# A change to a kernel

A Trainium2 kernel in Tile for eight cores. Each change is traced through the code before it is run; then its result is given, and at the end why.

## The inputs

From the reference program:

~~~python
D_MODEL = 1024
BATCH = 1
SEQ = 256
DEPTH = 2
GRID_W = 64
CTX_LEN = 256
CHUNK = 128
Q_BLOCK = 128
ROPE_THETA = 10000.0
EPS = 1e-6
A_GROUPS = 4
A_GROUP_DIM = 128
A_WIDTH = A_GROUPS * A_GROUP_DIM
B_HEADS = 4
B_KV_HEADS = 2
B_HEAD_DIM = 128
B_Q_WIDTH = B_HEADS * B_HEAD_DIM
B_KV_WIDTH = B_KV_HEADS * B_HEAD_DIM
AB_IN_WIDTH = 2 * A_WIDTH + B_Q_WIDTH + 2 * B_KV_WIDTH
AB_OUT_WIDTH = A_WIDTH + B_Q_WIDTH
C_HEADS = 8
C_Q_RANK = 384
C_KV_RANK = 256
C_NOPE = 128
C_ROPE = 64
C_V = 128
D_FF = 2816
N_EXPERTS = 8
TOP_K = 2
D_FF_EXPERT = 3584
kernel_name = 'hybrid_gmlp_gqa_mla_moe_diffusion_trunk'
~~~

The reference program's inputs, by name, type and shape, before any split over the cores:

~~~text
x: bfloat16 [1, 256, 1024]
c: bfloat16 [1, 1024]
ctx: bfloat16 [1, 256, 1024]
c_ctx: bfloat16 [1024]
ada_w: bfloat16 [2, 1024, 6144]
ada_b: bfloat16 [2, 6144]
g_pre_mix: bfloat16 [2, 1024]
g_post_mix: bfloat16 [2, 1024]
g_pre_ffn: bfloat16 [2, 1024]
g_post_ffn: bfloat16 [2, 1024]
ab_w_in: bfloat16 [1, 1024, 2048]
a_norm_g: bfloat16 [1, 512]
a_ws: bfloat16 [1, 4, 128, 128]
a_bs: bfloat16 [1, 4, 128]
b_qnorm_g: bfloat16 [1, 128]
b_knorm_g: bfloat16 [1, 128]
ab_w_out: bfloat16 [1, 1024, 1024]
ffn_w_in: bfloat16 [1, 1024, 5632]
ffn_w_out: bfloat16 [1, 2816, 1024]
mla_w_dq: bfloat16 [1, 1024, 384]
mla_qnorm_g: bfloat16 [1, 384]
mla_w_uq: bfloat16 [1, 384, 1536]
mla_w_dkv: bfloat16 [1, 1024, 320]
mla_kvnorm_g: bfloat16 [1, 256]
mla_w_ukv: bfloat16 [1, 256, 2048]
mla_w_o: bfloat16 [1, 1024, 1024]
moe_router: bfloat16 [1, 1024, 8]
moe_w_in: bfloat16 [1, 8, 1024, 7168]
moe_w_out: bfloat16 [1, 8, 3584, 1024]
~~~

## The kernel

This version passes the check below. Parts that the changes do not touch are left out, as marked.

~~~python
import numpy as np
import concourse.bass as bass
import concourse.tile as tile
from concourse import mybir
ACT = mybir.ActivationFunctionType
ALU = mybir.AluOpType
AX = mybir.AxisListType
F16, BF, F32 = mybir.dt.float16, mybir.dt.bfloat16, mybir.dt.float32
G = [list(range(8))]
EPS = 1e-6
ALL8 = ("core_a", "core_b", "hbm")
def input_shard_spec():
    return {
        "ada_w": (None, None, ALL8),
        "ada_b": (None, ALL8),
        "ffn_w_out": (None, ALL8, None),
        "mla_w_uq": (None, None, ALL8),
        "mla_w_ukv": (None, None, ALL8),
        "moe_w_in": (None, ALL8, None, None),
        "moe_w_out": (None, ALL8, None, None),
    }
def _rope(rot_dim):
    row = np.repeat(np.arange(4, dtype=np.float32), 64)
    col = np.tile(np.arange(64, dtype=np.float32), 4)
    nf = rot_dim // 4
    inv = (np.float32(10000.0) ** (-np.arange(nf, dtype=np.float32) / np.float32(nf))).astype(np.float32)
    ang = np.stack([row[:, None] * inv, col[:, None] * inv], axis=1)
    ang = np.broadcast_to(ang[:, :, None, :], (256, 2, 2, nf)).reshape(256, rot_dim)
    return np.cos(ang).astype(np.float32), np.sin(ang).astype(np.float32)
def kernel(tc, ins, outs):
    nc = tc.nc
    V, S, P, T = nc.vector, nc.scalar, nc.gpsimd, nc.tensor
    dma = nc.sync.dma_start
    out = outs[0]
    consts = np.zeros((128, 512), np.float32)
    consts[:, 0:128] = np.eye(128)
    consts[:, 128:256] = np.triu(np.ones((128, 128)), 1)
    consts[:, 256:384] = np.arange(128)[None, :]
    consts[:, 384:512] = 1.0
    cos_b, sin_b = _rope(128)
    sgn = np.ones((2, 2, 32), np.float32)
    sgn[:, 0] = -1
    rtab = np.concatenate([cos_b, sin_b * sgn.reshape(1, 128)], axis=1)
    cos_c, sin_c = _rope(64)
    pos = np.array([s * 128 + r * 16 + i for r in range(8) for s in range(2) for i in range(16)])
    ctab = np.stack([cos_c[pos].T, sin_c[pos].T], axis=1)
    c_dram = nc.inline_tensor(consts, name="c_consts")
    r_dram = nc.inline_tensor(np.ascontiguousarray(rtab), name="c_rtab")
    m_dram = nc.inline_tensor(np.ascontiguousarray(ctab), name="c_ctab")
    e_dram = nc.inline_tensor(np.eye(8, dtype=np.float32), name="c_eye8")
    pid = nc.sync.partition_id()
    s_ = pid % 2
    o_ = 1 - s_
    g_ = pid // 2
    kv_ = pid // 4
    POOL_BYTES = 202 * 1024
    LNEXP, GELU, SILU = "natural_log_exp_and_others", "gelu_apprx_tanh_and_others", "silu_and_others"
    last_fn = [None]
    NOSYNC = mybir.DependencyInfo(mybir.DependencyClass.NoSync, mybir.DependencyReason.DATA)
    def behind(x):
        if last_fn[0] is not None:
            tc.add_manual_dep(x.ins, last_fn[0], NOSYNC, reason="act order")
        last_fn[0] = x.ins.name
        return x
    def load_set(name):
        tc.keep_in_program_order(behind(S.preload_act_table_set(name)))
    def fn(*a, **k):
        return behind(S.activation(*a, **k))
    load_set(LNEXP)
    with (
        tc.sbuf_pool(name="big", bufs=1) as big,
        tc.psum_pool(name="ps", bufs=8) as pp,
        tc.sbuf_pool(name="tmp", bufs=1) as tmp,
    ):
        live = []
        ph_ = [0]
        pending = []
        def phase(n):
            ph_[0] = n
            while pending and pending[0][0] <= n:
                pending.pop(0)[1]()
        def later(n, dst, src):
            pending.append((n, lambda: dma(out=dst, in_=src)))
        def t_(shape, dt, name, a=None, e=None):
            a = ph_[0] if a is None else a
            e = a + 1 if e is None else e
            n = 1
            for d in shape[1:]:
                n *= d
            n = (n * (4 if dt == F32 else 2) + 63) // 64 * 64
            off = 0
            for o, m in sorted((o, m) for o, m, x, y in live if x <= e and a <= y):
                if o - off >= n:
                    break
                off = max(off, o + m)
            assert off + n <= POOL_BYTES, (name, off + n, a, e)
            live.append((off, n, a, e))
            return big.tile(shape, dt, name=name, offset=off)
        def bank(dt=F32, cols=None):
            return pp.tile([128, cols or (512 if dt == F32 else 1024)], dt, name="bank", tag="b")
        def exch(dst, src, pat, stream, kind):
            with tc.collective(replica_groups=G, shared_outs=[dst[:]], sems=1, stream=stream) as cc:
                (r,) = cc.sems
                inc = cc.remote_dma_broadcast_einops(dst[:], src[:], remote_sem=r, **{kind: pat})
                cc.wait_inc(r, inc, acquire=[dst[:]])
        ada = [t_([128, 8, 768], BF, "ada0", 0, 1), t_([128, 8, 768], BF, "ada1", 0, 5)]
        xt = t_([128, 4, 1024], BF, "xt", 0, 0)
# ... lines 108 to 116 left out
        wdkv = t_([128, 8, 320], BF, "wdkv", 2, 6)
        wo = t_([128, 8, 1024], BF, "wo", 5, 7)
        wuq = t_([128, 3, 192], BF, "wuq", 2, 6)
        wukv = t_([128, 2, 256], BF, "wukv", 2, 6)
        cc2 = t_([128, 2, 8], BF, "cc2")
        dma(out=cc2[:, 0, :], in_=ins["c"][0].rearrange("(p k) -> p k", k=8))
        dma(out=cc2[:, 1, :], in_=ins["c_ctx"].rearrange("(p k) -> p k", k=8))
        ada_src = [ins["ada_w"][l].rearrange("(p k) n -> p k n", k=8) for l in range(2)]
        for q in range(4):
            dma(out=ada[0][:, 2 * q:2 * q + 2, :], in_=ada_src[0][:, 2 * q:2 * q + 2, :])
        cst = t_([128, 512], F32, "cst", 0, 9)
        dma(out=cst[:], in_=c_dram[:, :])
        vecs = t_([128, 128], BF, "vecs", 0, 0)
        P.memset(vecs[:], 0.0)
        for n, nm in enumerate(("g_pre_mix", "g_post_mix", "g_pre_ffn", "g_post_ffn")):
            P.dma_start(out=vecs[16 * n:16 * n + 16, :], in_=ins[nm].rearrange("l (t p) -> (l t) p", p=128))
        P.dma_start(out=vecs[64:76, :], in_=ins["ada_b"].rearrange("l (t p) -> (l t) p", p=128))
        P.dma_start(out=vecs[76:79, :], in_=ins["mla_qnorm_g"].rearrange("l (t p) -> (l t) p", p=128))
        P.dma_start(out=vecs[79:81, :], in_=ins["mla_kvnorm_g"].rearrange("l (t p) -> (l t) p", p=128))
        xl, xc = ins["x"][0], ins["ctx"][0]
        for n, (src, h) in enumerate(((xl, s_), (xc, s_), (xl, o_), (xc, o_))):
            dma(out=xt[:, n, :], in_=src[bass.ds(h * 128, 128), :])
        xo = t_([64, 1024], BF, "xo")
        for n in range(4):
            src = xl if n < 2 else xc
            dma(out=xo[16 * n:16 * n + 16, :], in_=src[bass.ds(pid * 16 + (n % 2) * 128, 16), :])
        wab = ins["ab_w_in"][0].rearrange("(k p) n -> p k n", p=128)
        for n, off in enumerate((1024 + g_ * 128, 1536 + kv_ * 128, 1792 + kv_ * 128, 512 + g_ * 128, g_ * 128)):
            dma(out=wmix[:, :, n * 128:(n + 1) * 128], in_=wab[:, :, bass.ds(off, 128)])
        rt = t_([128, 2, 256], F32, "rt", 0, 1)
        dma(out=rt[:, 0, :], in_=r_dram[bass.ds(s_ * 128, 128), :])
        dma(out=rt[:, 1, :], in_=r_dram[bass.ds(o_ * 128, 128), :])
        gb = t_([128, 3, 128], BF, "gb", 0, 2)
        dma(out=gb[:, 0, :], in_=ins["b_qnorm_g"][0].partition_broadcast(128))
        dma(out=gb[:, 1, :], in_=ins["b_knorm_g"][0].partition_broadcast(128))
        dma(out=gb[:, 2, :], in_=ins["a_norm_g"][0][bass.ds(g_ * 128, 128)].partition_broadcast(128))
        wsr = t_([128, 128], BF, "wsr", 0, 0)
        dma(out=wsr[:], in_=ins["a_ws"][0][bass.ds(g_, 1), :, :].rearrange("a i j -> (a i) j"))
        bsr = t_([1, 128], BF, "bsr", 0, 2)
        dma(out=bsr[:], in_=ins["a_bs"][0][bass.ds(g_, 1), :])
        ct = t_([64, 2, 256], F32, "ct", 0, 6)
        dma(out=ct[:], in_=m_dram[:, :, :])
        cto = t_([64, 2, 32], F32, "cto", 0, 6)
        dma(out=cto[:], in_=m_dram[:, :, bass.ds(pid * 32, 32)])
        sel = t_([128, 8], F32, "sel", 0, 8)
        dma(out=sel[:], in_=e_dram[bass.ds(pid, 1), :].rearrange("a b -> (a b)").partition_broadcast(128))
        wo_src = ins["ab_w_out"][0].rearrange("(k p) n -> p k n", p=128)
        for q in range(4):
            dma(out=wout[:, 2 * q:2 * q + 2, :], in_=wo_src[:, 2 * q:2 * q + 2, :])
        fsrc = ins["ffn_w_in"][0].rearrange("(k p) n -> p k n", p=128)
        for h in range(2):
            for q in range(2):
                dma(out=fwi[:, 4 * q:4 * q + 4, h, :], in_=fsrc[:, 4 * q:4 * q + 4, bass.ds(pid * 352 + h * 2816, 352)])
        dma(out=fwo[:, 0:2, :], in_=ins["ffn_w_out"][0][0:256, :].rearrange("(k p) n -> p k n", p=128))
        dma(out=fwo[0:96, 2, :], in_=ins["ffn_w_out"][0][256:352, :])
        for q in range(4):
            dma(out=ada[1][:, 2 * q:2 * q + 2, :], in_=ada_src[1][:, 2 * q:2 * q + 2, :])
        rtr = t_([128, 8, 8], BF, "rtr", 0, 7)
        dma(out=rtr[:], in_=ins["moe_router"][0].rearrange("(k p) n -> p k n", p=128))
        later(2, wdkv[:], ins["mla_w_dkv"][0].rearrange("(k p) n -> p k n", p=128))
        later(2, wdq[:], ins["mla_w_dq"][0].rearrange("(k p) n -> p k n", p=128))
        later(2, wuq[:], ins["mla_w_uq"][0].rearrange("(k p) n -> p k n", p=128))
        later(2, wukv[:], ins["mla_w_ukv"][0].rearrange("(k p) n -> p k n", p=128))
        mwi = {}
        mis = ins["moe_w_in"][0, 0].rearrange("(k p) n -> p k n", p=128)
        wos = ins["mla_w_o"][0].rearrange("(k p) n -> p k n", p=128)
        for n, q in enumerate((0, 2, 1, 3)):
            a_ = (2, 2, 4, 5)[n]
            if n == 3:
                for h in range(4):
                    later(5, wo[:, 2 * h:2 * h + 2, :], wos[:, 2 * h:2 * h + 2, :])
            for k in range(8):
                t = t_([128, 1792], BF, "mwi%d_%d" % (q, k), a_, 8.3 if n < 2 else 8.6)
                mwi[q, k] = t
                later(a_, t[:], mis[:, k, q * 1792:(q + 1) * 1792])
        mwo = []
        mos = ins["moe_w_out"][0, 0].rearrange("(f p) n -> p f n", p=128)
        for q in range(14):
            a_ = 7 if q < 2 else 8 if q < 7 else 8.5
            t = t_([128, 2, 1024], BF, "mwo%d" % q, a_, 8.8)
            mwo.append(t)
            later(a_, t[:], mos[:, 2 * q:2 * q + 2, :])
        id32, ut, iota, on32 = cst[:, 0:128], cst[:, 128:256], cst[:, 256:384], cst[:, 384:512]
        idb = t_([128, 128], BF, "idb", 0, 9)
        idh = t_([128, 128], F16, "idh", 0, 9)
        onb = t_([128, 128], BF, "onb", 0, 9)
        utb = t_([128, 128], BF, "utb", 0, 9)
        V.tensor_copy(idb[:], id32)
        V.tensor_copy(idh[:], id32)
        V.tensor_copy(onb[:], on32)
        V.tensor_copy(utb[:], ut)
        epst = t_([128, 1], F32, "epst", 0, 9)
        V.memset(epst[:], EPS)
        def bc(ap, n):
            return ap.unsqueeze(len(ap.shape)).to_broadcast(list(ap.shape) + [n])
        def bcm(ap, n):
            return ap.unsqueeze(1).to_broadcast([ap.shape[0], n] + list(ap.shape[1:]))
        def rstd_of(dst, src, n):
            fn(dst, src, ACT.Ln, bias=epst[0:dst.shape[0], :], scale=1.0 / n)
            fn(dst, dst, ACT.Exp, scale=-0.5)
        cf = t_([128, 2, 8], F32, "cf")
        ce = t_([128, 2, 8], F32, "ce")
        V.tensor_copy(cf[:], cc2[:])
        fn(ce[:], cf[:], ACT.Exp, scale=-1.0)
        V.tensor_scalar(ce[:], ce[:], 1.0, None, ALU.add)
        V.reciprocal(ce[:], ce[:])
        V.tensor_tensor(ce[:], cf[:], ce[:], ALU.mult)
        act = t_([128, 8, 4], F16, "act", 0, 5)
        ce_v = ce[:].rearrange("p l k -> p k l")
        V.tensor_copy(act[:, :, 0:2], ce_v)
        V.tensor_tensor(act[:, :, 2:4], ce_v, act[:, :, 0:2], ALU.subtract)
        pv = bank(BF)
        T.transpose(pv[:, 0:128], vecs[:], idb[:])
        vT = t_([128, 128], F32, "vT", 0, 9)
        V.tensor_copy(vT[:], pv[:, 0:128])
        mall, A1, A2, GG1, GG2 = [], [], [], [], []
        def ada_stage(l):
            pa = bank()
            for k in range(8):
# ... lines 236 to 269 left out
        for k in range(8):
            sq = tmp.tile([128, 512], BF, name="sq", bufs=2)
# ... lines 272 to 286 left out
        CG = t_([128, 6, 128], F32, "CG", 0, 2)
        SG = t_([128, 3, 128], F32, "SG", 0, 2)
# ... lines 289 to 321 left out
        QK = t_([128, 6, 128], F32, "QK", e=2)
# ... lines 323 to 358 left out
        S.copy(kT[:].rearrange("p a b -> p (a b)"), pk[:])
        def softmax(ps, n, scale, tag):
            mx = t_([128, 1], F32, "mx" + tag)
            sm = t_([128, 1], F32, "sm" + tag)
            pf = t_([128, n], F32, "pf" + tag, e=ph_[0])
            ph = t_([128, n], F16, "ph" + tag, e=ph_[0])
            V.tensor_reduce(mx[:], ps, AX.X, ALU.max)
            V.tensor_scalar(mx[:], mx[:], -scale, None, ALU.mult)
            fn(pf[:], ps, ACT.Exp, bias=mx[:], scale=scale, accum_out=sm[:])
            V.reciprocal(sm[:], sm[:])
            V.tensor_scalar(ph[:], pf[:], sm[:], None, ALU.mult)
            return ph
        def pv_of(ph, n, vtiles, dst):
            pt = bank(F16)
            nb = n // 128
            for b in range(nb):
                T.transpose(pt[:, b * 128:(b + 1) * 128], ph[:, b * 128:(b + 1) * 128], idh[:])
            pT = tmp.tile([128, 512], F16, name="pT", bufs=2)
            V.tensor_copy(pT[:, 0:n], pt[:, 0:n])
            for b in range(nb):
                T.matmul(dst, lhsT=vtiles[b], rhs=pT[:, b * 128:(b + 1) * 128], start=(b == 0), stop=(b == nb - 1), skip_group_check=True)
# ... lines 380 to 406 left out
        def post(py, nt, nl, xr, gg, a2, b2, tag, last=False):
            nn = 8 * nt
            sq = tmp.tile([128, 512], BF, name="sq", bufs=2)
            S.activation(sq[:, 0:nn], py[:, 0:nn], ACT.Square)
            ps = bank()
            for k in range(8):
                T.matmul(ps[:, 0:nt], lhsT=onb[:], rhs=sq[:, k * nt:(k + 1) * nt], start=(k == 0), stop=(k == 7))
            r = t_([128, nt], F32, "r" + tag)
            rstd_of(r[:], ps[:, 0:nt], 1024)
            y = t_([128, 8, nt], F32, "y" + tag)
            V.tensor_tensor(y[:], py[:, 0:nn].rearrange("p (k t) -> p k t", t=nt), bcm(r[:], 8), ALU.mult)
            tl = nt // nl
            def v16(ap):
                return ap.rearrange("p k (l t) -> p (k l) t", t=tl)
            def cv(ap):
                return bc(ap[:, :, 0:nl].rearrange("p k l -> p (k l)") if nl == 2 else ap[:, :, 0], tl)
            V.tensor_tensor(v16(y[:]), v16(y[:]), cv(gg), ALU.mult)
            V.tensor_tensor(xr, xr, y[:], ALU.add)
            if last:
                return None
            sq = tmp.tile([128, 512], BF, name="sq", bufs=2)
            S.activation(sq[:, 0:nn].rearrange("p (k t) -> p k t", t=nt), xr, ACT.Square)
            ps = bank()
            for k in range(8):
                T.matmul(ps[:, 0:nt], lhsT=onb[:], rhs=sq[:, k * nt:(k + 1) * nt], start=(k == 0), stop=(k == 7))
            r2 = t_([128, nt], F32, "r2" + tag)
            rstd_of(r2[:], ps[:, 0:nt], 1024)
            V.tensor_tensor(y[:], xr, bcm(r2[:], 8), ALU.mult)
            V.tensor_tensor(v16(y[:]), v16(y[:]), cv(a2), ALU.mult)
            return y, v16(y[:]), cv(b2), v16
        py = bank()
# ... lines 438 to 453 left out
        for k in range(8):
            for m in range(3):
                for h, pb in ((0, pg), (1, pu2)):
                    T.matmul(pb[m][0:msz[m], :], lhsT=fwi[:, k, h, m * 128:m * 128 + msz[m]], rhs=fv[:, :, k, :], start=(k == 0), stop=(k == 7))
        hid = t_([128, 3, 512], F16, "hid")
        def swiglu(dst, g, u, n, w):
            e = tmp.tile([128, 512], F32, name="sge", bufs=2)
            fn(e[0:n, 0:w], g, ACT.Silu)
            V.tensor_tensor(dst, e[0:n, 0:w], u, ALU.mult)
        for m in range(3):
            swiglu(hid[0:msz[m], m, :], pg[m][0:msz[m], :], pu2[m][0:msz[m], :], msz[m], 512)
        ysrc = t_([128, 8, 8, 64], F16, "ysrc")
        for dt in range(8):
            pb = bank()
            for m in range(3):
                T.matmul(pb[:], lhsT=fwo[0:msz[m], m, dt * 128:(dt + 1) * 128], rhs=hid[0:msz[m], m, :], start=(m == 0), stop=(m == 2))
            (S.copy if dt % 2 else V.tensor_copy)(ysrc[:, :, dt, :], pb[:].rearrange("p (s t) -> p s t", t=64))
        load_set(LNEXP)
        phase(5)
        yr = t_([128, 8, 512], F16, "yr")
        exch(yr, ysrc[:].rearrange("p s k t -> p s (k t)"), "R p S f -> S p R f", "a2a2", "rearrange")
        py = bank()
        for r in range(8):
            T.matmul(py[:], lhsT=idh[:], rhs=yr[:, r, :], start=(r == 0), stop=(r == 7))
        ada_stage(1)
        y, yv, bv, v16 = post(py, 64, 2, xres[:], GG2[0], A1[1], mall[1][0], "p1")
        h1 = t_([128, 8, 64], F16, "h1")
        V.tensor_tensor(v16(h1[:]), yv, bv, ALU.add)
        phase(6)
        wrk = t_([128, 8, 64], BF, "wrk", 4, 6)
        wrq = t_([128, 3, 64], BF, "wrq", 4, 6)
        for (dstw, srcw, K) in ((wrk, wdkv[:, :, 256:320], 8), (wrq, wuq[:, :, 128:192], 3)):
            dv = dstw[:].rearrange("p k (a b f) -> p k a b f", a=2, b=2)
            sv_ = srcw.rearrange("p k (a b f) -> p k a b f", a=2, b=2)
            for a in range(2):
                P.tensor_scalar(dv[:, :, a, 0, :], sv_[:, :, a, 1, :], -1.0, None, ALU.mult)
                P.tensor_copy(dv[:, :, a, 1, :], sv_[:, :, a, 0, :])
        pc = bank()
        first = [True]
        def mm(dst, lhsT, rhs, stop):
            T.matmul(dst, lhsT=lhsT, rhs=rhs, start=first[0], stop=stop, skip_group_check=True)
            first[0] = False
        for j in range(2):
            for k in range(8):
# ... lines 498 to 502 left out
        for k in range(8):
            T.matmul(pr[0:64, 0:64], lhsT=wdkv[:, k, 256:320], rhs=h1[:, k, :], start=(k == 0), stop=(k == 7), skip_group_check=True)
        for k in range(8):
            T.matmul(pr[0:64, 64:96], lhsT=wrk[:, k, :], rhs=h1[:, k, 0:32], start=False, stop=(k == 7), skip_group_check=True)
        sc = t_([128, 224], BF, "sc")
        S.activation(sc[:], pc[:, 0:224], ACT.Square)
        pn = bank()
        for j in range(2):
            T.matmul(pn[:, 0:64], lhsT=onb[:], rhs=sc[:, j * 64:(j + 1) * 64], start=(j == 0), stop=False, skip_group_check=True)
        for j in range(3):
            T.matmul(pn[:, 64:96], lhsT=onb[:], rhs=sc[:, 128 + j * 32:160 + j * 32], start=False, stop=(j == 2), skip_group_check=True)
        rn = t_([128, 96], F32, "rn")
        rstd_of(rn[:, 0:64], pn[:, 0:64], 256)
# ... lines 516 to 555 left out
        vv = t_([128, 4, 128], F16, "vv")
        S.copy(vv[:].rearrange("p a b -> p (a b)"), pvv[:])
        SC1 = 192.0 ** -0.5
        os_ = t_([128, 256], F16, "os")
        for qt in range(2):
            psc = bank()
            T.matmul(psc[:], lhsT=qn[:, qt * 128:(qt + 1) * 128], rhs=kn[:], start=True, stop=False)
            T.matmul(psc[:], lhsT=qrh[:, qt * 128:(qt + 1) * 128], rhs=kva[0:64, :, 224:288], start=False, stop=True)
            ph = softmax(psc[:], 512, SC1, "c%d" % qt)
            pov = bank()
            pv_of(ph, 512, [vv[:, b, :] for b in range(4)], pov[:, 0:128])
            S.copy(os_[:, qt * 128:(qt + 1) * 128], pov[:, 0:128])
        phase(7)
        r3 = t_([128, 8, 32], F16, "r3")
        exch(r3, os_[:].rearrange("p (s t) -> p s t", t=32), "R p S f -> S p R f", "a2a3", "rearrange")
        py = bank()
        for dt in range(8):
            for kk in range(8):
                T.matmul(py[:, dt * 32:(dt + 1) * 32], lhsT=wo[:, kk, dt * 128:(dt + 1) * 128], rhs=r3[:, kk, :],
                         start=(dt == 0 and kk == 0), stop=(kk == 7), skip_group_check=True)
        xl_ = t_([128, 8, 32], F32, "xl_", e=9)
        P.tensor_copy(xl_[:], xres[:, :, 0:32])
        y, yv, bv, v16 = post(py, 32, 1, xl_[:], GG1[1], A2[1], mall[1][3], "p2")
        f3 = t_([128, 8, 32], F32, "f3")
        V.tensor_tensor(v16(f3[:]), yv, bv, ALU.add)
        f3h = t_([128, 8, 32], F16, "f3h")
        V.tensor_copy(f3h[:], f3[:])
        rtf = t_([128, 8, 8], F32, "rtf", 4, 7)
        P.tensor_copy(rtf[:], rtr[:])
        plg = bank()
        for s in range(2):
            for k in range(8):
                T.matmul(plg[0:16, s * 8:(s + 1) * 8], lhsT=f3[:, k, s * 16:(s + 1) * 16], rhs=rtf[:, k, :], start=(s == 0 and k == 0), stop=(k == 7), skip_group_check=True)
        ft = t_([16, 2, 1032], F16, "ft")
        ptk = [bank(F16), bank(F16)]
        for s in range(2):
            for k in range(8):
                T.transpose(ptk[s][0:16, k * 128:(k + 1) * 128], f3h[:, k, s * 16:(s + 1) * 16], idh[:])
        S.copy(ft[:, 0, 0:1024], ptk[0][0:16, :])
        V.tensor_copy(ft[:, 1, 0:1024], ptk[1][0:16, :])
        lg = t_([16, 2, 8], F32, "lg")
        V.tensor_copy(lg[:], plg[0:16, 0:16].rearrange("p (s e) -> p s e", e=8))
        for s in range(2):
            m8 = t_([16, 8], F32, "m8_%d" % s)
            V.max(m8[:], lg[:, s, :])
            nm = t_([16, 1], F32, "nm%d" % s)
            V.tensor_scalar(nm[:], m8[:, 0:1], -1.0, None, ALU.mult)
            ex = t_([16, 8], F32, "ex%d" % s)
            fn(ex[:], lg[:, s, :], ACT.Exp, bias=nm[:])
            e2 = t_([16, 1], F32, "e2_%d" % s)
            fn(e2[:], m8[:, 1:2], ACT.Exp, bias=nm[:])
            V.tensor_scalar(e2[:], e2[:], 1.0, None, ALU.add)
            V.reciprocal(e2[:], e2[:])
            V.tensor_scalar(ex[:], ex[:], e2[:], None, ALU.mult)
            gt = ft[:, s, 1024:1032]
            V.scalar_tensor_tensor(gt, lg[:, s, :], m8[:, 1:2], ex[:], ALU.is_ge, ALU.mult)
        load_set(SILU)
        phase(8)
        fg = t_([128, 2, 1032], F16, "fg", e=8.2)
        exch(fg, ft, "R i s f -> S (R i) s f", "ag4", "repeat")
        gts = t_([128, 2, 8], F32, "gts")
        V.tensor_tensor(gts[:], fg[:, :, 1024:1032], bcm(sel[:], 2), ALU.mult)
        gate = t_([128, 2], F32, "gate")
        V.tensor_reduce(gate[:], gts[:], AX.X, ALU.add)
        msk = t_([128, 2], F32, "msk")
        V.tensor_scalar(msk[:], gate[:], 0.0, None, ALU.is_gt)
        mskb = t_([128, 2], BF, "mskb")
        V.tensor_copy(mskb[:], msk[:])
        ppos = bank()
        T.matmul(ppos[:, 0:2], lhsT=utb[:], rhs=mskb[:], start=True, stop=False, skip_group_check=True)
        T.matmul(ppos[:, 1:2], lhsT=onb[:], rhs=mskb[:, 0:1], start=False, stop=True, skip_group_check=True)
        posn = t_([128, 2], F32, "posn")
        V.tensor_copy(posn[:], ppos[:, 0:2])
        ms = t_([128, 8, 256], F16, "ms", 8.7, 9)
        def moe_pass(tag, base):
            Pm = t_([128, 2, 128], F16, "Pm" + tag)
            Pg = t_([128, 2, 128], F16, "Pg" + tag)
            ps_ = posn
            for s in range(2):
                V.tensor_scalar(Pm[:, s, :], iota, ps_[:, s:s + 1], msk[:, s:s + 1], ALU.is_equal, ALU.mult)
                V.tensor_scalar(Pg[:, s, :], Pm[:, s, :], gate[:, s:s + 1], None, ALU.mult)
            xe = t_([128, 8, 128], F16, "xe" + tag)
            for h in range(2):
                px = bank()
                for d4 in range(4):
                    dt = h * 4 + d4
                    for s in range(2):
                        T.matmul(px[:, d4 * 128:(d4 + 1) * 128], lhsT=fg[:, s, dt * 128:(dt + 1) * 128], rhs=Pm[:, s, :],
                                 start=(d4 == 0 and s == 0), stop=(s == 1), skip_group_check=True)
                (S.copy if h else V.tensor_copy)(xe[:, h * 4:h * 4 + 4, :].rearrange("p a b -> p (a b)"), px[:])
            pgt = bank(F16)
            for s in range(2):
                T.transpose(pgt[:, s * 128:(s + 1) * 128], Pg[:, s, :], idh[:])
            PgT = t_([128, 256], F16, "PgT" + tag)
            V.tensor_copy(PgT[:], pgt[:, 0:256])
            hT = t_([128, 28, 128], F16, "hT" + tag)
            for b in range(7):
                if b == 4:
                    phase(8.5)
                pgx, pux = bank(), bank()
                for j4 in range(4):
                    j = b * 4 + j4
                    for h, pb in ((0, pgx), (2, pux)):
                        for k in range(8):
                            T.matmul(pb[:, j4 * 128:(j4 + 1) * 128], lhsT=mwi[h + j // 14, k][:, (j % 14) * 128:(j % 14 + 1) * 128], rhs=xe[:, k, :],
                                     start=(j4 == 0 and k == 0), stop=(k == 7), skip_group_check=True)
                swiglu(hT[:, b * 4:b * 4 + 4, :].rearrange("p a b -> p (a b)"), pgx[:], pux[:], 128, 512)
            load_set(LNEXP)
            phase(8.7)
            pe = [bank(), bank()]
            for f in range(28):
                for h in range(2):
                    T.matmul(pe[h][:], lhsT=hT[:, f, :], rhs=mwo[f // 2][:, f % 2, h * 512:(h + 1) * 512], start=(f == 0), stop=(f == 27))
            ye = t_([128, 1024], F16, "ye" + tag, 8.7, 9)
            S.copy(ye[:, 0:512], pe[0][:])
            V.tensor_copy(ye[:, 512:1024], pe[1][:])
            rhs = PgT[:].rearrange("p (s r i) -> p r s i", s=2, i=16)
            for h in range(4):
                pcb = bank()
                for d2 in range(2):
                    dt = h * 2 + d2
                    T.matmul(pcb[:, d2 * 256:(d2 + 1) * 256], lhsT=ye[:, dt * 128:(dt + 1) * 128], rhs=rhs, start=(d2 == 0), stop=True, skip_group_check=True)
                for d2 in range(2):
                    dt = h * 2 + d2
                    (S.copy if d2 else V.tensor_copy)(ms[:, :, dt * 32:(dt + 1) * 32], pcb[:, d2 * 256:(d2 + 1) * 256].rearrange("p (s t) -> p s t", t=32))
        moe_pass("a", 0)
        phase(9)
        mr = t_([128, 8, 256], F16, "mr")
        exch(mr, ms, "R p S f -> S p R f", "a2a4", "rearrange")
        py = bank()
        for r in range(8):
            T.matmul(py[:, 0:256], lhsT=idh[:], rhs=mr[:, r, :], start=(r == 0), stop=(r == 7))
        post(py, 32, 1, xl_[:], GG2[1], None, None, "p3", last=True)
        xb = t_([128, 8, 32], BF, "xb")
        V.tensor_copy(xb[:], xl_[:])
        ot = t_([16, 2, 1024], BF, "ot")
        ptk = [bank(BF), bank(BF)]
        for s in range(2):
            for k in range(8):
                T.transpose(ptk[s][0:16, k * 128:(k + 1) * 128], xb[:, k, s * 16:(s + 1) * 16], idb[:])
        S.copy(ot[:, 0, :], ptk[0][0:16, :])
        V.tensor_copy(ot[:, 1, :], ptk[1][0:16, :])
        og = t_([128, 2, 1024], BF, "og")
        exch(og, ot, "R i s f -> S (R i) s f", "ag5", "repeat")
        dma(out=out[0].rearrange("(s p) d -> p s d", p=128), in_=og[:])
~~~

## The check

Each version is built for the chip and then run in the instruction-level simulator with its race detector on. The run must end, and the outputs must be finite and agree with the reference within bounds. A version can fail by a data race, a semaphore race, a deadlock, NaN or inf, wrong values, a read of memory that it has not written, or a refusal by the build. The simulator fills memory that was never written with NaN and refuses most reads of bytes that still belong to an earlier tile. Tile gives a tile its slot at its first write; tiles of one tag take their slots in the order in which the code first writes them, while other ready work may be reordered; a deadlock over slots is found when the kernel is built.

## Change 1, to the kernel above

~~~diff
--- before.py
+++ after.py
@@ -1,3 +1,4 @@
+from contextlib import ExitStack
 import numpy as np
 import concourse.bass as bass
 import concourse.tile as tile
@@ -16,8 +17,8 @@
         "ffn_w_out": (None, ALL8, None),
         "mla_w_uq": (None, None, ALL8),
         "mla_w_ukv": (None, None, ALL8),
-        "moe_w_in": (None, ALL8, None, None),
-        "moe_w_out": (None, ALL8, None, None),
+        "moe_w_in": (None, "core_a", None, None),
+        "moe_w_out": (None, "core_a", ("core_b", "hbm"), None),
     }
 def _rope(rot_dim):
     row = np.repeat(np.arange(4, dtype=np.float32), 64)
@@ -35,7 +36,6 @@
     consts = np.zeros((128, 512), np.float32)
     consts[:, 0:128] = np.eye(128)
     consts[:, 128:256] = np.triu(np.ones((128, 128)), 1)
-    consts[:, 256:384] = np.arange(128)[None, :]
     consts[:, 384:512] = 1.0
     cos_b, sin_b = _rope(128)
     sgn = np.ones((2, 2, 32), np.float32)
@@ -47,7 +47,8 @@
     c_dram = nc.inline_tensor(consts, name="c_consts")
     r_dram = nc.inline_tensor(np.ascontiguousarray(rtab), name="c_rtab")
     m_dram = nc.inline_tensor(np.ascontiguousarray(ctab), name="c_ctab")
-    e_dram = nc.inline_tensor(np.eye(8, dtype=np.float32), name="c_eye8")
+    i_dram = nc.inline_tensor(np.ascontiguousarray(np.broadcast_to(np.arange(1, 257, dtype=np.float32), (128, 256))), name="c_iota")
+    e_dram = nc.inline_tensor(np.repeat(np.arange(8, dtype=np.float32).reshape(2, 4), 4, axis=0), name="c_mine")
     pid = nc.sync.partition_id()
     s_ = pid % 2
     o_ = 1 - s_
@@ -69,14 +70,17 @@
     load_set(LNEXP)
     with (
         tc.sbuf_pool(name="big", bufs=1) as big,
-        tc.psum_pool(name="ps", bufs=8) as pp,
         tc.sbuf_pool(name="tmp", bufs=1) as tmp,
+        ExitStack() as late,
     ):
+        early = ExitStack()
+        psum = [early.enter_context(tc.psum_pool(name="ps", bufs=8))]
         live = []
         ph_ = [0]
         pending = []
         def phase(n):
             ph_[0] = n
+            pending.sort(key=lambda x: x[0])
             while pending and pending[0][0] <= n:
                 pending.pop(0)[1]()
         def later(n, dst, src):
@@ -97,7 +101,7 @@
             live.append((off, n, a, e))
             return big.tile(shape, dt, name=name, offset=off)
         def bank(dt=F32, cols=None):
-            return pp.tile([128, cols or (512 if dt == F32 else 1024)], dt, name="bank", tag="b")
+            return psum[-1].tile([128, cols or (512 if dt == F32 else 1024)], dt, name="bank", tag="b", bufs=8 if len(psum) == 1 else 2)
         def exch(dst, src, pat, stream, kind):
             with tc.collective(replica_groups=G, shared_outs=[dst[:]], sems=1, stream=stream) as cc:
                 (r,) = cc.sems
@@ -158,8 +162,6 @@
         dma(out=ct[:], in_=m_dram[:, :, :])
         cto = t_([64, 2, 32], F32, "cto", 0, 6)
         dma(out=cto[:], in_=m_dram[:, :, bass.ds(pid * 32, 32)])
-        sel = t_([128, 8], F32, "sel", 0, 8)
-        dma(out=sel[:], in_=e_dram[bass.ds(pid, 1), :].rearrange("a b -> (a b)").partition_broadcast(128))
         wo_src = ins["ab_w_out"][0].rearrange("(k p) n -> p k n", p=128)
         for q in range(4):
             dma(out=wout[:, 2 * q:2 * q + 2, :], in_=wo_src[:, 2 * q:2 * q + 2, :])
@@ -177,26 +179,31 @@
         later(2, wdq[:], ins["mla_w_dq"][0].rearrange("(k p) n -> p k n", p=128))
         later(2, wuq[:], ins["mla_w_uq"][0].rearrange("(k p) n -> p k n", p=128))
         later(2, wukv[:], ins["mla_w_ukv"][0].rearrange("(k p) n -> p k n", p=128))
-        mwi = {}
-        mis = ins["moe_w_in"][0, 0].rearrange("(k p) n -> p k n", p=128)
         wos = ins["mla_w_o"][0].rearrange("(k p) n -> p k n", p=128)
-        for n, q in enumerate((0, 2, 1, 3)):
-            a_ = (2, 2, 4, 5)[n]
-            if n == 3:
-                for h in range(4):
-                    later(5, wo[:, 2 * h:2 * h + 2, :], wos[:, 2 * h:2 * h + 2, :])
-            for k in range(8):
-                t = t_([128, 1792], BF, "mwi%d_%d" % (q, k), a_, 8.3 if n < 2 else 8.6)
-                mwi[q, k] = t
-                later(a_, t[:], mis[:, k, q * 1792:(q + 1) * 1792])
-        mwo = []
-        mos = ins["moe_w_out"][0, 0].rearrange("(f p) n -> p f n", p=128)
-        for q in range(14):
-            a_ = 7 if q < 2 else 8 if q < 7 else 8.5
-            t = t_([128, 2, 1024], BF, "mwo%d" % q, a_, 8.8)
-            mwo.append(t)
-            later(a_, t[:], mos[:, 2 * q:2 * q + 2, :])
-        id32, ut, iota, on32 = cst[:, 0:128], cst[:, 128:256], cst[:, 256:384], cst[:, 384:512]
+        wi0, wi1, wi2, wo2 = [], [], [], []
+        fq = pid % 4
+        for h in range(4):
+            later(5, wo[:, 2 * h:2 * h + 2, :], wos[:, 2 * h:2 * h + 2, :])
+        for (lst, n0, nf, ph_e, when) in ((wi0, 0, 256, 8.3, (2, 2, 2, 2)), (wi1, 256, 256, 8.4, (2, 2, 2, 4)), (wi2, 512, 384, 8.6, (4, 4, 5, 5))):
+            for e in range(4):
+                a_ = when[e]
+                lst.append(t_([128, 8, 2, nf], BF, "wi%d_%d" % (n0, e), a_, ph_e))
+                es = ins["moe_w_in"][0, e].rearrange("(k p) n -> p k n", p=128)
+                for k4 in range(2):
+                    for h in range(2):
+                        later(a_, lst[e][:, k4 * 4:k4 * 4 + 4, h, :], es[:, k4 * 4:k4 * 4 + 4, bass.ds(fq * 896 + (h * 3584 + n0), nf)])
+        for e in range(4):
+            a_ = (8, 8.35, 8.35, 8.5)[e]
+            wo2.append(t_([128, 7, 1024], BF, "wob%d" % e, a_, 8.9))
+            es = ins["moe_w_out"][0, e].rearrange("(f p) n -> p f n", p=128)
+            for f0, f1 in ((0, 4), (4, 7)):
+                later(a_, wo2[e][:, f0:f1, :], es[:, f0:f1, :])
+        id32, ut, on32 = cst[:, 0:128], cst[:, 128:256], cst[:, 384:512]
+        i256 = t_([128, 256], F32, "i256", 4, 6)
+        later(4, i256[:], i_dram[:, :])
+        iota = t_([128, 256], F16, "iota", 4, 9)
+        mine = t_([128, 4], F32, "mine", 4, 8)
+        later(4, mine[:], e_dram[bass.ds(pid, 1), :].rearrange("a b -> (a b)").partition_broadcast(128))
         idb = t_([128, 128], BF, "idb", 0, 9)
         idh = t_([128, 128], F16, "idh", 0, 9)
         onb = t_([128, 128], BF, "onb", 0, 9)
@@ -479,6 +486,7 @@
         y, yv, bv, v16 = post(py, 64, 2, xres[:], GG2[0], A1[1], mall[1][0], "p1")
         h1 = t_([128, 8, 64], F16, "h1")
         V.tensor_tensor(v16(h1[:]), yv, bv, ALU.add)
+        P.tensor_copy(iota[:], i256[:])
         phase(6)
         wrk = t_([128, 8, 64], BF, "wrk", 4, 6)
         wrq = t_([128, 3, 64], BF, "wrq", 4, 6)
@@ -586,7 +594,7 @@
         for s in range(2):
             for k in range(8):
                 T.matmul(plg[0:16, s * 8:(s + 1) * 8], lhsT=f3[:, k, s * 16:(s + 1) * 16], rhs=rtf[:, k, :], start=(s == 0 and k == 0), stop=(k == 7), skip_group_check=True)
-        ft = t_([16, 2, 1032], F16, "ft")
+        ft = t_([16, 2, 1028], F16, "ft")
         ptk = [bank(F16), bank(F16)]
         for s in range(2):
             for k in range(8):
@@ -595,90 +603,141 @@
         V.tensor_copy(ft[:, 1, 0:1024], ptk[1][0:16, :])
         lg = t_([16, 2, 8], F32, "lg")
         V.tensor_copy(lg[:], plg[0:16, 0:16].rearrange("p (s e) -> p s e", e=8))
+        m8 = t_([16, 2, 8], F32, "m8")
+        i8 = t_([16, 2, 8], mybir.dt.uint32, "i8")
         for s in range(2):
-            m8 = t_([16, 8], F32, "m8_%d" % s)
-            V.max(m8[:], lg[:, s, :])
-            nm = t_([16, 1], F32, "nm%d" % s)
-            V.tensor_scalar(nm[:], m8[:, 0:1], -1.0, None, ALU.mult)
-            ex = t_([16, 8], F32, "ex%d" % s)
-            fn(ex[:], lg[:, s, :], ACT.Exp, bias=nm[:])
-            e2 = t_([16, 1], F32, "e2_%d" % s)
-            fn(e2[:], m8[:, 1:2], ACT.Exp, bias=nm[:])
-            V.tensor_scalar(e2[:], e2[:], 1.0, None, ALU.add)
-            V.reciprocal(e2[:], e2[:])
-            V.tensor_scalar(ex[:], ex[:], e2[:], None, ALU.mult)
-            gt = ft[:, s, 1024:1032]
-            V.scalar_tensor_tensor(gt, lg[:, s, :], m8[:, 1:2], ex[:], ALU.is_ge, ALU.mult)
+            V.max_with_indices(m8[:, s, :], i8[:, s, :], lg[:, s, :])
+        V.tensor_copy(ft[:, :, 1024:1026], i8[:, :, 0:2])
+        ex = t_([16, 2, 2], F32, "ex")
+        V.tensor_tensor(ex[:, :, 0:1], m8[:, :, 1:2], m8[:, :, 0:1], ALU.subtract)
+        fn(ex[:, :, 0:1], ex[:, :, 0:1], ACT.Exp)
+        V.tensor_scalar(ex[:, :, 1:2], ex[:, :, 0:1], 1.0, None, ALU.add)
+        V.reciprocal(ex[:, :, 1:2], ex[:, :, 1:2])
+        V.tensor_copy(ft[:, :, 1026:1027], ex[:, :, 1:2])
+        V.tensor_tensor(ft[:, :, 1027:1028], ex[:, :, 0:1], ex[:, :, 1:2], ALU.mult)
         load_set(SILU)
         phase(8)
-        fg = t_([128, 2, 1032], F16, "fg", e=8.2)
+        fg = t_([128, 2, 1028], F16, "fg", e=8.2)
         exch(fg, ft, "R i s f -> S (R i) s f", "ag4", "repeat")
-        gts = t_([128, 2, 8], F32, "gts")
-        V.tensor_tensor(gts[:], fg[:, :, 1024:1032], bcm(sel[:], 2), ALU.mult)
-        gate = t_([128, 2], F32, "gate")
-        V.tensor_reduce(gate[:], gts[:], AX.X, ALU.add)
-        msk = t_([128, 2], F32, "msk")
-        V.tensor_scalar(msk[:], gate[:], 0.0, None, ALU.is_gt)
-        mskb = t_([128, 2], BF, "mskb")
-        V.tensor_copy(mskb[:], msk[:])
+        phase(8.1)
+        early.close()
+        psum.append(late.enter_context(tc.psum_pool(name="ps2", bufs=1)))
+        wide = [psum[-1].tile([128, 1024], F32, name="wide%d" % i) for i in range(3)]
+        for i in range(3):
+            V.memset(wide[i][:], 0.0)
+        turn = [0]
+        def e4(ap):
+            return ap.rearrange("p (e n) -> p e n", n=256)
+        oh = t_([128, 2, 2, 4], F32, "oh")
+        gsel = t_([128, 2, 2, 4], F32, "gsel")
+        V.tensor_tensor(oh[:], fg[:, :, 1024:1026].unsqueeze(3).to_broadcast([128, 2, 2, 4]),
+                        mine[:].unsqueeze(1).unsqueeze(1).to_broadcast([128, 2, 2, 4]), ALU.is_equal)
+        M = t_([128, 2, 4], BF, "M")
+        V.tensor_tensor(M[:], oh[:, :, 0, :], oh[:, :, 1, :], ALU.add)
+        M2 = t_([128, 4], BF, "M2")
+        V.tensor_tensor(M2[:], M[:, 0, :], M[:, 1, :], ALU.add)
         ppos = bank()
-        T.matmul(ppos[:, 0:2], lhsT=utb[:], rhs=mskb[:], start=True, stop=False, skip_group_check=True)
-        T.matmul(ppos[:, 1:2], lhsT=onb[:], rhs=mskb[:, 0:1], start=False, stop=True, skip_group_check=True)
-        posn = t_([128, 2], F32, "posn")
-        V.tensor_copy(posn[:], ppos[:, 0:2])
+        T.matmul(ppos[:, 8:12], lhsT=onb[:], rhs=M2[:], start=True, stop=True, skip_group_check=True)
+        T.matmul(ppos[:, 4:8], lhsT=onb[:], rhs=M[:, 0, :], start=False, stop=False, skip_group_check=True)
+        T.matmul(ppos[:, 0:8], lhsT=utb[:], rhs=M[:].rearrange("p a b -> p (a b)"), start=False, stop=True, skip_group_check=True)
+        tabi = t_([1, 8], mybir.dt.int32, "tabi", e=9)
+        V.tensor_scalar(tabi[:, 0:4], ppos[0:1, 8:12], 1.0, 256.0, ALU.max, ALU.min)
+        V.tensor_reduce(tabi[:, 4:5], ppos[0:1, 8:12], AX.X, ALU.max)
+        _, cnts = nc.values_load_multi_w_load_instructions(
+            tabi[0:1, 0:4], engines=[T.engine], min_val=1, max_val=256,
+            skip_runtime_bounds_check_because="the min and max that write the table clamp it")
+        shp = [T.shape_register(e) for e in range(4)]
+        for e in range(4):
+            T.move_shape([shp[e]], [[(1, cnts[e])]])
+        pos = t_([128, 2, 4], F32, "pos")
+        V.scalar_tensor_tensor(pos[:], ppos[:, 0:8].rearrange("p (s e) -> p s e", e=4), 1.0, M[:], ALU.add, ALU.mult)
+        Pm = t_([128, 2, 4, 256], BF, "Pm", e=8.2)
+        Pg = t_([128, 2, 4, 256], F16, "Pg", e=8.9)
+        xe = t_([128, 8, 1024], BF, "xe", e=8.6)
+        hid2 = t_([128, 7, 1024], BF, "hid2", e=8.9)
+        for s in range(2):
+            for e in range(4):
+                V.tensor_scalar(Pm[:, s, e, :], iota[:], pos[:, s, e:e + 1], None, ALU.is_equal)
+        P.tensor_tensor(gsel[:], oh[:], fg[:, :, 1026:1028].unsqueeze(3).to_broadcast([128, 2, 2, 4]), ALU.mult)
+        gt = t_([128, 2, 4], F32, "gt")
+        P.tensor_tensor(gt[:], gsel[:, :, 0, :], gsel[:, :, 1, :], ALU.add)
+        for s in range(2):
+            for e in range(4):
+                P.tensor_scalar(Pg[:, s, e, :], Pm[:, s, e, :], gt[:, s, e:e + 1], None, ALU.mult)
+        def dyn(ps, e, w, rhs, start, stop):
+            T.matmul(ps[0:w.shape[1], e * 256:(e + 1) * 256].shape_from_register(shp[e]), lhsT=w,
+                     rhs=rhs[:, e * 256:(e + 1) * 256].shape_from_register(shp[e]),
+                     start=start and e % 2 == 0, stop=stop, skip_group_check=True)
+        def wide_tile():
+            turn[0] += 1
+            return wide[turn[0] % 3]
+        for dt in range(8):
+            px = wide_tile()
+            for e in range(4):
+                for s in range(2):
+                    dyn(px, e, fg[:, s, dt * 128:(dt + 1) * 128], Pm[:, s, :, :].rearrange("p e n -> p (e n)"), s == 0, s == 1)
+            (S.copy if dt % 2 else V.tensor_copy)(xe[:, dt, :], px[:])
+        PgT = t_([128, 4, 256], F16, "PgT", 8.5, 9)
+        def flip(chunk, dst):
+            pgt = bank(F16)
+            for e in range(4):
+                for s in range(2):
+                    T.transpose(pgt[:, e * 256 + s * 128:e * 256 + s * 128 + 128], Pg[:, s, e, chunk * 128:(chunk + 1) * 128], idh[:])
+            V.tensor_copy(dst[:].rearrange("p q t -> p (q t)"), pgt[:])
+        def win(ws, h, f):
+            ps = wide_tile()
+            for k in range(8):
+                for e in range(4):
+                    dyn(ps, e, ws[e][:, k, h, f * 128:(f + 1) * 128], xe[:, k, :], k == 0, k == 7)
+            return ps
+        sgs = [t_([128, 1024], BF, "sg%d" % i, 8.1, 8.9) for i in range(2)]
+        for f in range(7):
+            ws, fl = (wi0, f) if f < 2 else (wi1, f - 2) if f < 4 else (wi2, f - 4)
+            if f in (2, 4):
+                phase(8.35 if f == 2 else 8.5)
+            pg_ = win(ws, 0, fl)
+            fn(sgs[f % 2][:], pg_[:], ACT.Silu)
+            pu_ = win(ws, 1, fl)
+            V.tensor_tensor(hid2[:, f, :], sgs[f % 2][:], pu_[:], ALU.mult)
+            if f == 4:
+                flip(0, PgT)
+        load_set(LNEXP)
+        phase(8.7)
         ms = t_([128, 8, 256], F16, "ms", 8.7, 9)
-        def moe_pass(tag, base):
-            Pm = t_([128, 2, 128], F16, "Pm" + tag)
-            Pg = t_([128, 2, 128], F16, "Pg" + tag)
-            ps_ = posn
-            for s in range(2):
-                V.tensor_scalar(Pm[:, s, :], iota, ps_[:, s:s + 1], msk[:, s:s + 1], ALU.is_equal, ALU.mult)
-                V.tensor_scalar(Pg[:, s, :], Pm[:, s, :], gate[:, s:s + 1], None, ALU.mult)
-            xe = t_([128, 8, 128], F16, "xe" + tag)
-            for h in range(2):
-                px = bank()
-                for d4 in range(4):
-                    dt = h * 4 + d4
-                    for s in range(2):
-                        T.matmul(px[:, d4 * 128:(d4 + 1) * 128], lhsT=fg[:, s, dt * 128:(dt + 1) * 128], rhs=Pm[:, s, :],
-                                 start=(d4 == 0 and s == 0), stop=(s == 1), skip_group_check=True)
-                (S.copy if h else V.tensor_copy)(xe[:, h * 4:h * 4 + 4, :].rearrange("p a b -> p (a b)"), px[:])
-            pgt = bank(F16)
-            for s in range(2):
-                T.transpose(pgt[:, s * 128:(s + 1) * 128], Pg[:, s, :], idh[:])
-            PgT = t_([128, 256], F16, "PgT" + tag)
-            V.tensor_copy(PgT[:], pgt[:, 0:256])
-            hT = t_([128, 28, 128], F16, "hT" + tag)
-            for b in range(7):
-                if b == 4:
-                    phase(8.5)
-                pgx, pux = bank(), bank()
-                for j4 in range(4):
-                    j = b * 4 + j4
-                    for h, pb in ((0, pgx), (2, pux)):
-                        for k in range(8):
-                            T.matmul(pb[:, j4 * 128:(j4 + 1) * 128], lhsT=mwi[h + j // 14, k][:, (j % 14) * 128:(j % 14 + 1) * 128], rhs=xe[:, k, :],
-                                     start=(j4 == 0 and k == 0), stop=(k == 7), skip_group_check=True)
-                swiglu(hT[:, b * 4:b * 4 + 4, :].rearrange("p a b -> p (a b)"), pgx[:], pux[:], 128, 512)
-            load_set(LNEXP)
-            phase(8.7)
-            pe = [bank(), bank()]
-            for f in range(28):
-                for h in range(2):
-                    T.matmul(pe[h][:], lhsT=hT[:, f, :], rhs=mwo[f // 2][:, f % 2, h * 512:(h + 1) * 512], start=(f == 0), stop=(f == 27))
-            ye = t_([128, 1024], F16, "ye" + tag, 8.7, 9)
-            S.copy(ye[:, 0:512], pe[0][:])
-            V.tensor_copy(ye[:, 512:1024], pe[1][:])
-            rhs = PgT[:].rearrange("p (s r i) -> p r s i", s=2, i=16)
-            for h in range(4):
-                pcb = bank()
-                for d2 in range(2):
-                    dt = h * 2 + d2
-                    T.matmul(pcb[:, d2 * 256:(d2 + 1) * 256], lhsT=ye[:, dt * 128:(dt + 1) * 128], rhs=rhs, start=(d2 == 0), stop=True, skip_group_check=True)
-                for d2 in range(2):
-                    dt = h * 2 + d2
-                    (S.copy if d2 else V.tensor_copy)(ms[:, :, dt * 32:(dt + 1) * 32], pcb[:, d2 * 256:(d2 + 1) * 256].rearrange("p (s t) -> p s t", t=32))
-        moe_pass("a", 0)
+        ya = t_([128, 8, 4, 256], F16, "ya", 8.7, 9)
+        yT = [t_([128, 512], F16, "yT%d" % i, 8.7, 9) for i in range(2)]
+        def back(dt, chunk, PT):
+            i = dt % 2
+            pty = bank(F16)
+            for e in range(4):
+                T.transpose(pty[:, e * 128:(e + 1) * 128], ya[:, dt, e, chunk * 128:(chunk + 1) * 128], idh[:])
+            V.tensor_copy(yT[i][:], pty[:, 0:512])
+            pcb = bank()
+            for e in range(4):
+                T.matmul(pcb[:, 0:256], lhsT=yT[i][:, e * 128:(e + 1) * 128], rhs=PT[:, e, :].rearrange("p (s r i) -> p r s i", s=2, i=16),
+                         start=(e == 0), stop=(e == 3))
+            dst = ms[:, :, dt * 32:(dt + 1) * 32]
+            src = pcb[:, 0:256].rearrange("p (s t) -> p s t", t=32)
+            if chunk:
+                V.tensor_tensor(dst, src, dst, ALU.add)
+            else:
+                V.tensor_copy(dst, src)
+        for dt in range(8):
+            ps = wide_tile()
+            for f in range(7):
+                for e in range(4):
+                    dyn(ps, e, wo2[e][:, f, dt * 128:(dt + 1) * 128], hid2[:, f, :], f == 0, f == 6)
+            S.copy(ya[:, dt, :, :].rearrange("p e n -> p (e n)"), ps[:])
+            if dt:
+                back(dt - 1, 0, PgT)
+        back(7, 0, PgT)
+        PgT1 = t_([128, 4, 256], F16, "PgT1", 8.7, 9)
+        most = nc.values_load(tabi[0:1, 4:5], engines=[T.engine, V.engine], min_val=0, max_val=512,
+                              skip_runtime_bounds_check_because="a count of at most 512 tokens")
+        with tc.If(most > 128):
+            flip(1, PgT1)
+            for dt in range(8):
+                back(dt, 1, PgT1)
         phase(9)
         mr = t_([128, 8, 256], F16, "mr")
         exch(mr, ms, "R p S f -> S p R f", "a2a4", "rearrange")
~~~

### Trace

1. The diff in order.
 - Sharding: `moe_w_in` by "core_a"; `moe_w_out` also by ("core_b", "hbm").
 - `consts` loses its iota columns; `i_dram` (128×256, values 1..256) and a new `e_dram` (8×4) come in.
 - PSUM: pool `ps` (8 banks) is closed after "ag4"; `ps2` holds three `wide` tiles plus tag "b" with `bufs=2`. `pending` is sorted.
 - `sel`, `mwi`, `mwo` go; `wi0`, `wi1`, `wi2`, `wo2`, `i256`, `iota`, `mine` come.
 - `P.tensor_copy(iota[:], i256[:])` in phase 5.
 - Routing: `max_with_indices`, `ft`/`fg` 1028 wide.
 - The expert pass: per-core counts, shape registers, `dyn` matmuls, `flip`, `back`, and an `If`.

2. Sharding and indices. `np.repeat(arange(8).reshape(2,4), 4, axis=0)` gives rows 0..3 = [0,1,2,3] and rows 4..7 = [4,5,6,7]. With the axis order of `ALL8`, core_a is the high bit, so pid 5 holds experts 4..7 and `fq` = 1. Its input columns are 896 + h·3584 + n0, with chunks 256+256+384 = 896. Its `moe_w_out` shard has 3584/4 = 896 = 7·128 rows, which `[128, 7, 1024]` takes. Summing over eight cores in "a2a4" therefore covers each expert and each hidden slice once.

3. Loads. Is `iota` read before it is written? `later(4, i256...)` is issued at or before `phase(5)`, and the P copy comes after that in phase 5, inside `i256`'s life 4..6. Sorting by key keeps equal keys in order and lets the `wo` entries (5) be queued ahead of entries with 2. `wi0` ends at 8.3 and is last used at f=1, before `phase(8.35)`. `wi1` ends at 8.4 and is last used at f=3, before `phase(8.5)`. `wo2[3]` is issued at 8.5. These lives agree with their uses.

4. Sizes in `t_`. The function counts 2 bytes for any dtype but F32, while `i8` is uint32 and `tabi` int32. `i8`: 16 elements count 32, padded to 64; the true size is 64. `tabi`: 8 elements count 16, padded to 64; the true size is 32. Padding covers both.

5. `mine` has life 4..8 but is read after `phase(8.1)`. Can its bytes be taken first? A tile beginning at 8.1 may be placed over it. The first write to any such tile is `oh`, in the instruction that reads `mine`; the others are written later and would be ordered behind that read. Only `oh` at exactly those bytes would make a cycle. Placement is first fit: `mine` overlaps `ada1` (0..5), so it cannot lie in that region, while `oh` may. The offsets depend on allocations in lines 108 to 116 and others left out, so a collision is not shown. This stays a remote risk.

6. Space. Near 8.1 the large tiles are `wi0` 32, `wi1` 32, `wi2` 48, `wo2[0]` 14, `xe` 16, `hid2` 14, `Pm`, `Pg`, `fg` and `sgs` about 4 each: roughly 176 KiB of 202, plus constants. At 8.5: 48+56+16+14+10 = 144 KiB. The exact first-fit total cannot be formed with allocations left out.

7. PSUM. Each `wide` is 4096 bytes, two banks; three make six, and "b" with two makes eight. The old pool's last reads (`lg`, `ft`) precede its close. `late` is unwound before `tmp` and `big`. Does any stretch hold more than two "b" tiles? `back` holds `pty` and `pcb`; `post` holds `py` and `ps`; the final `ptk` needs two after those are read. `ppos` and one `pgt` also fit. No slot cycle appears.

8. Routing. `max_with_indices` gets 8 logits. The weights are 1/(1+x) and x/(1+x) with x = exp(m1−m0), equal to the old gate. Indices 0..7 are exact in F16. `oh` compares [128,2,2,4] broadcasts. The `Exp` comes before `load_set(SILU)`; `LNEXP` returns after the last Silu through `behind`.

9. Positions. The first `ppos` matmul starts at 8:12 and clears the bank's bits. The second finds 4:8 clear and overwrites. The third overwrites 0:4 and adds to 4:8. The Trainium skill's PSUM page states that behaviour: without `first_mm`, add where the bit is set, overwrite where it is clear. The result is the exclusive prefix, with half 0's totals added to half 1. `pos` is that plus 1, times M, so unrouted tokens give 0 and never equal iota's 1..256. One PSUM input and one SBUF input suit the Vector instruction.

10. Counts. An expert gets at most 256 of 256 tokens, so the clamp at 256 loses nothing; 0 becomes 1, a column of zeros. `tabi` is written by V before both register loads. `most` uses the unclamped maximum.

11. `dyn` groups. e=0 and 1 share one bank, e=2 and 3 the next. For `px`: e=0,s=0 clears, s=1 adds, e=1,s=0 overwrites clear bits, e=2 clears the next bank. For `win`: at k=0, e=0 clears, e=1 does not, e=2 clears, e=3 does not; at k=4 and k=7 all add. No start falls on an open neighbour's partial sum. The last `wo2` trip (dt=7, f=6) has the same form.

12. Columns past the count. Are they read unwritten? `V.memset(wide[i][:], 0.0)` writes all 1024 columns of all three tiles. Counts never change, so those columns remain zero; clearing bits does not change data. `xe`, `hid2` (Silu(0)·0) and `ya` stay zero there, hence no NaN.

13. Combination. `flip` puts slots on partitions and [e, s, token] in columns: 4·256 F16 = one 2 KiB bank. `back` makes yT[slot, d] and contracts over slots; its 256 outputs run r, s, i, matching `ms[:, :, dt*32:...]`. Chunk 0 writes all of `ms`, dt 0 through 7. Slots 128..255 are nonzero only where a count exceeds 128, and then the `If` adds them. The `If` body uses only T and V, the two engines that loaded `most`. `PgT1` is written and read only inside it. `Pg` lives to 8.9.

14. Engines. The P instructions touch only SBUF (`gsel`, `gt`, `Pg`, `iota`); none reads PSUM. The mix of F16 `fg` with BF `Pm` keeps two 16-bit operands. The removed `sel`, `posn` and gate reads have no remaining reader in the printed lines.

15. Weighing. No certain fault is found. The riskiest new access is the full-width read of `px[:]` after register-length matmuls; the three memsets close it. Remaining doubt lies in `mine`'s life ending at 8, first-fit space, how the builder takes the `If`, and how it takes shape registers on matmuls, on which the Trainium skill does not say. `ada_stage` is partly left out and untouched. The forecast is a pass.

Verdict before the run: it passes the check (chance of passing: 70 in 100).

### Result

The version passed the check.

## Why change 1 passed

A near version read memory that it had not written, or went out of bounds:

~~~text
concourse.bass_interp.WorkerFailure: Worker process crashed during simulation: 1 (exit code 1), 2 (exit code 1), 3 (exit code 1), 4 (exit code 1), 5 (exit code 1), 6 (exit code 1), 7 (exit code 1), 8 (exit code 1)
Worker 1 raised RuntimeError: Attempt to read data for sbuf tensor i256_201 (id: 49) accessed memory that's potentially conflicting with
- pfb0_591 (line 101, id: 92)
(The other workers' errors are in this exception's `raised`, and on stderr.)
~~~

From that version to this one:

~~~diff
--- before.py
+++ after.py
@@ -81,4 +81,5 @@
         def phase(n):
             ph_[0] = n
+            pending.sort(key=lambda x: x[0])
             while pending and pending[0][0] <= n:
                 pending.pop(0)[1]()
@@ -198,5 +199,4 @@
             for f0, f1 in ((0, 4), (4, 7)):
                 later(a_, wo2[e][:, f0:f1, :], es[:, f0:f1, :])
-        pending.sort(key=lambda x: x[0])
         id32, ut, on32 = cst[:, 0:128], cst[:, 128:256], cst[:, 384:512]
         i256 = t_([128, 256], F32, "i256", 4, 6)
~~~

The place where it could most easily have broken is `P.tensor_copy(iota[:], i256[:])` in phase 5. Its source is filled only by the queued `later(4, i256[:], i_dram[:, :])`. The rule lies in the code: `while pending and pending[0][0] <= n` looks only at the head, so an entry behind a larger key is not reached.

The near version sorted once, after the `wo2` loop, and then appended the `i256` and `mine` entries with key 4 behind the last key, 8.5. Its `phase(5)` stopped at the first larger key. The load of `i256` would have been issued at `phase(8.5)`, after the copy in program order. The message fits: a read of `i256_201` met bytes that `pfb0_591` had held. By its name `pfb0` is likely the `pf` tile of `softmax`; that call is among the left-out lines.

Here `pending.sort(key=lambda x: x[0])` stands in `phase`, so both key 4 entries come before the entries of 5, and `phase(5)` at the latest issues them, ahead of the copy. In the near version `mine` would also have been read, after `phase(8.1)`, before its load; not run.

On a chip. No chip run of this version is shown, and a pass in the simulator leaves that open.

The trace in hindsight. Step 3 decided it: `later(4, i256...)` goes out no later than `phase(5)`. It spoke of the sort only for the `wo` entries, without the head-only loop, and did not cover `mine`, the other entry appended late. Step 6 is false in "roughly 176 KiB of 202": its listed terms, 32+32+48+14+16+14+4·4, give 172; its 144 is right. Step 15 named the `px[:]` read as riskiest, while the near version broke at `i256`. Step 2's high bit for core_a was inferred from axis order. The pass settles, for the build and simulator, the doubts over `mine`'s life ending at 8, the space total that rested on left-out lines, and shape registers with `If`.

To carry over. When entries are appended to a queue that stops at its first larger key, check that any sort runs after the last append, and that each queued load is issued before its first reader.
